# A change to a kernel

A Trainium2 kernel in Tile. Each change is traced through the code before it is run; then its result is given, and at the end why.

## The inputs

From the reference program:

~~~python
D_MODEL = 1024
BATCH = 1
SEQ = 512
DEPTH = 1
CTX_LEN = 256
GRID_W = 64
N_HEADS = 16
N_KV_HEADS = 4
GROUP = N_HEADS // N_KV_HEADS
HEAD_DIM = D_MODEL // N_HEADS
ATTN_WIDTH = N_HEADS * HEAD_DIM
KV_WIDTH = N_KV_HEADS * HEAD_DIM
WINDOW = 128
Q_BLOCK = 128
ROPE_BASE = 10000.0
CONV_WIDTH = D_MODEL
CONV_SIZE = 3
N_EXPERTS = 16
EXPERT_FF = D_MODEL
CAPACITY_FACTOR = 2
N_MOD = 6
IN_WIDTH = ATTN_WIDTH + 2 * KV_WIDTH + 3 * CONV_WIDTH + 2 * D_MODEL
EPS = 1e-6
NEG_INF = -1e30
CHUNK = 64
EXPAND = 2
E_A = EXPAND * D_MODEL // 2
E_B = EXPAND * D_MODEL // 2
A_GROUPS = 8
A_BLOCK = 128
B_GROUPS = 8
CONV_WIDTH_2 = 31
PLE_DIM = 256
NORM_EPS = 1e-6
LN_EPS = 1e-5
N_IN = 3 * E_A + 3 * E_B + 2 * D_MODEL
SPLIT_IDX = [E_A, 2 * E_A, 3 * E_A, 3 * E_A + E_B, 3 * E_A + 2 * E_B,
             3 * E_A + 3 * E_B, 3 * E_A + 3 * E_B + D_MODEL]
_drawn_inputs = setup_inputs
def setup_inputs(seed=0):
    out = dict(first_inputs(seed))
    for name, value in second_inputs(seed + 1).items():
        if name != "x":
            out[name + "_2"] = value
    return out
def setup_inputs(seed=0):
    import zlib
    import numpy as np
    out = dict(_drawn_inputs(seed))
    spreads = {}
    factors = {'ctx': 4.488,
     'b_mod': 2.902,
     'norm1_g': 6.328,
     'attn_sink': 8.0,
     'norm2_g': 28.949,
     'final_norm_g': 2.942,
     'b_in_2': 5.691,
     'a_ln_g_2': 22.746,
     'a_ln_b_2': 56.334,
     'a_bs_2': 8.874,
     'b_conv_b_2': 8.0,
     'b_gn_g_2': 16.178,
     'b_gn_b_2': 43.548,
     'ple_norm_g_2': 38.319,
     'c_ctx': 2.89}
    for name, (base, spread) in spreads.items():
        noise = np.random.default_rng([zlib.crc32(name.encode()), seed]).standard_normal(out[name].shape)
        drawn = base * np.exp(spread * noise) if base else spread * noise
        out[name] = jnp.asarray(drawn.astype(out[name].dtype))
    for name, factor in factors.items():
        out[name] = (out[name] * factor).astype(out[name].dtype)
    return out
~~~

## The kernel

This version passes the check below. Parts that the changes do not touch are left out, as marked.

~~~python
from contextlib import ExitStack
import numpy as np
import concourse.bass as bass
import concourse.tile as tile
from concourse import mybir
from concourse._compat import with_exitstack
F32 = mybir.dt.float32
F32R = mybir.dt.float32r
BF16 = mybir.dt.bfloat16
AF = mybir.ActivationFunctionType
OP = mybir.AluOpType
PSUM = bass.MemoryType.PSUM
T, D, L, HD, NE, CAP = 512, 1024, 256, 64, 16, 64
KT = D // 128
NT = T // 128
NEG = -1e30
def _layout(*parts):
    out, off = {}, 0
    for name, n in parts:
        out[name] = slice(off, off + n)
# ... lines 21 to 23 left out
CL = _layout(("ident", 128), ("sel", 2), ("tok", NT), ("iota", 64),
             ("cos", NT * HD), ("sin", NT * HD), ("mask", 896), ("cmask", 128))
def _constants():
    c = np.zeros((128, CL["total"]), np.float32)
    p = np.arange(128)
    c[:, CL["ident"]] = np.eye(128, dtype=np.float32)
# ... lines 30 to 36 left out
    ang = np.concatenate([ar, ar, ac, ac], -1)
    sgn = np.where((np.arange(64) % 32) < 16, np.float32(-1), np.float32(1))
    c[:, CL["cos"]] = np.cos(ang).reshape(NT, 128, 64).transpose(1, 0, 2).reshape(128, -1)
    c[:, CL["sin"]] = (np.sin(ang) * sgn).reshape(NT, 128, 64).transpose(1, 0, 2).reshape(128, -1)
    q, k = p[:, None], p[None, :]
    prev = np.where(k >= q, 0.0, NEG).astype(np.float32)
    nxt = np.where(k <= q, 0.0, NEG).astype(np.float32)
    z = np.zeros((128, 128), np.float32)
    z2 = np.zeros((128, 256), np.float32)
    c[:, CL["mask"]] = np.concatenate([z2, prev, z, nxt, z2], 1)
    c[:, CL["cmask"]] = ((q // 64) >= (k // 64))
    c[:, CL["iota"]] = np.arange(1, 65)[None]
    return c
@with_exitstack
def tile_two_blocks(ctx: ExitStack, tc: tile.TileContext, a, out):
    nc = tc.nc
    ACT, DVE, PE, POOL, SP = nc.scalar, nc.vector, nc.tensor, nc.gpsimd, nc.sync
    ctx.enter_context(tc.manual_schedule())
    cp = ctx.enter_context(tc.tile_pool(name="cp", bufs=1))
    bp = ctx.enter_context(tc.tile_pool(name="bp", bufs=11))
    wp = ctx.enter_context(tc.tile_pool(name="wp", bufs=2))
    dp = ctx.enter_context(tc.tile_pool(name="dp", bufs=1, space=bass.MemoryType.DRAM))
    def big(name, shape, dt=F32):
        return bp.tile([128] + shape, dt, name=name, tag="B")
    def flat(name):
        v = a[name]
        if len(v.shape) > 1:
            names = " ".join(f"d{i}" for i in range(len(v.shape)))
            v = v.rearrange(f"{names} -> ({names})")
        return v
    def rows(name):
        v = flat(name)
        return v.rearrange("(r p) -> r p", p=128), v.shape[0] // 128
    def brow(name, off, n):
        return bass.AP(tensor=a[name].tensor, offset=a[name].offset + off, ap=[[0, 128], [1, n]])
    kvp = ExitStack()
# ... lines 73 to 80 stand in the diff
        return cur["ps"].tile([128, 1024], F32, name=name, tag="s2", bufs=1)
    nc0 = CL["cos"].start
    cst = cp.tile([128, nc0], F32, name="cst")
    ACT.dma_start(out=cst, in_=a["consts"][:, 0:nc0])
    def C(name):
        s = CL[name]
        return cst[:, s] if s.stop <= nc0 else cst2[:, s.start - nc0:s.stop - nc0]
    ident = C("ident")
    vc = ep.tile([16, 128], F32, name="vc", tag="vc", bufs=1)
    x_d = a["x"][0].rearrange("(t p) d -> p t d", p=128)
    xb = [big(f"x{i}", [2, D]) for i in range(2)]
    cb = big("ctx", [2, D])
    SP.dma_start(out=xb[0], in_=x_d[:, 0:2])
    for i, n in enumerate(("c", "c_ctx")):
        SP.dma_start(out=vc[8 * i:8 * i + 8], in_=rows(n)[0])
    SP.dma_start(out=xb[1], in_=x_d[:, 2:4])
    groups = [["norm1_g", "b_mod", "conv_w", "norm2_g", "b_conv_b_2", "b_gn_g_2", "b_gn_b_2",
               "final_norm_g", "norm_g_2"],
              ["b_in_2", "a_ln_g_2", "a_ln_b_2"]]
    col, used = {}, []
    vt_ = big("vrows", [4, 128])
    vt = [vt_[:, i] for i in range(4)]
    loads = []
    for gi, g in enumerate(groups):
        r = 0
        for n in g:
            v, k = rows(n)
            loads.append((vt[gi][r:r + k], v))
            col[n] = (gi, r)
            r += k
        used.append(r)
    cw_rows, _ = rows("b_conv_w_2")
    c1 = 128 - used[1]
    loads += [(vt[1][used[1]:128], cw_rows[0:c1]), (vt[2], cw_rows[c1:c1 + 128]),
              (vt[3][0:248 - 128 - c1], cw_rows[c1 + 128:248])]
    for d_, v in loads[:2]:
        ACT.dma_start(out=d_, in_=v)
# ... lines 118 to 124 left out
    cols = [cp.tile([128, 128], F32, name=f"cols{gi}") for gi in range(4)]
    def column(name, i, n=1):
        gi, r = col[name]
        return cols[gi][:, r + i:r + i + n]
    def ctap(tap, ct):
        r = tap * 8 + ct
        gi, r = (1, used[1] + r) if r < c1 else ((2, r - c1) if r < c1 + 128 else (3, r - c1 - 128))
        return cols[gi][:, r:r + 1]
# ... lines 133 to 143 left out
    def rstd(dst, src, n, eps):
        DVE.tensor_scalar(dst, src, 1.0 / n, eps, op0=OP.mult, op1=OP.add)
        power(dst)
    zer = ep.tile([1, 512], BF16, name="zer", tag="zer", bufs=1)
    DVE.memset(zer, 0.0)
    def warm(n):
        p_ = bank()
# ... lines 151 to 154 left out
    class Weights:
# ... lines 156 to 159 left out
        def load(self, upto):
            while self.nd <= min(upto, len(self.specs) - 1):
                w, c0 = self.specs[self.nd][:2]
# ... lines 163 to 165 left out
                SP.dma_start(out=raw, in_=w[:, c0:c0 + n].rearrange("(k p) n -> p k n", p=128))
                self.raw[self.nd] = raw
                self.nd += 1
        def begin(self):
# ... lines 170 to 179 left out
            if kind in self.allocs:
                hi, lo = self.allocs[kind](sh)
            else:
                hi = wp.tile([128] + sh, F32R, name="wh", tag="wh")
                lo = wp.tile([128] + sh, F32R, name="wl", tag="wl")
            self.parts[i] = (hi, lo)
            self.load(i + 2)
            return raw, hi, lo
        def steps(self, i, n=4, lo_engine=None):
# ... lines 189 to 191 left out
            def step(j, second):
                if not st:
                    st.extend(self.begin())
                raw, hi, lo = st
                k = raw.shape[1] // n
                ks = slice(k * j, k * j + k)
                if second:
                    (lo_engine or DVE).tensor_tensor(lo[:, ks], raw[:, ks], hi[:, ks].bitcast(F32), op=OP.subtract)
                else:
                    ACT.activation(hi[:, ks], raw[:, ks], AF.Copy)
            return [lambda j=j: step(j // 2, j % 2) for j in range(2 * n)]
        def split(self, upto):
            while self.ns <= min(upto, len(self.specs) - 1):
                for f in self.steps(self.ns):
# ... lines 206 to 214 left out
    class Split:
# ... lines 216 to 221 left out
        def hi(self, k, s=slice(None)):
            return self.h[k // self.per][:, k % self.per, s]
        def lo(self, k, s=slice(None)):
            return self.l[k // self.per][:, k % self.per, s]
        def put(self, k, src, s=slice(None)):
            ACT.activation(self.hi(k, s), src, AF.Copy)
            DVE.tensor_sub(self.lo(k, s), src, self.hi(k, s).bitcast(F32))
    def mm3(ps, ah, al, bh, bl, first, last):
        PE.matmul(ps, ah, bh, start=first, stop=False)
        PE.matmul(ps, ah, bl, start=False, stop=False)
        PE.matmul(ps, al, bh, start=False, stop=last)
    def gemm_ct(ps, w, m, xs, nk=KT):
        wh, wl = w
        ms = slice(m * 128, m * 128 + 128)
        for k in range(nk):
            mm3(ps, wh[:, k, ms], wl[:, k, ms], xs.hi(k), xs.lo(k), k == 0, k == nk - 1)
            yield
    def gemm_tc(ps, w, t, xs, nk=KT):
        wh, wl = w
        ts = slice(t * 128, t * 128 + 128)
        for k in range(nk):
            mm3(ps, xs.hi(k, ts), xs.lo(k, ts), wh[:, k], wl[:, k], k == 0, k == nk - 1)
# ... lines 244 to 248 left out
    class Filler:
        def __init__(self):
            self.q, self.late, self.acc, self.steps = [], [], 0.0, 0
        def add(self, gen):
            self.q.append(gen)
        def defer(self, steps, fn):
            self.late.append([steps, fn])
# ... lines 256 to 262 left out
        def fill(self, n):
            while n > 0 and self.q:
                try:
                    next(self.q[0])
                    n -= 1
                    self.steps -= 1
# ... lines 269 to 271 left out
        def share(self):
            self.acc += self.steps / self.shares if self.steps > 0 else 0
# ... lines 274 to 285 left out
    F = Filler()
    p_ = bank()
    PE.transpose(p_[:, :16], vc, ident[:16, :16])
# ... lines 289 to 293 left out
    def put_cols(gi, n=128):
        p_ = bank()
        PE.transpose(p_[:, :n], vt[gi][:n], ident[:n, :n])
        ACT.activation(cols[gi][:, :n], p_[:, :n], AF.Copy)
    def mod_rows(w, pool, bufs=2):
        p_ = bank("pb", (256,))
        for k in range(KT):
            j = k % 4
            PE.matmul(p_[32 * j:32 * j + 32], sT[:, k, :], w[:, k], start=(k < 4), stop=(k >= 4),
                      tile_position=(0, 32 * j))
        mr = pool.tile([128, 256], F32, name="mr", tag="mr", bufs=bufs)
        ACT.activation(mr, p_, AF.Copy)
        return mr
    def mod_cols(n, mr):
        p_ = bank("pb", (256,))
        c = 2 * n
        for j in range(2):
            PE.matmul(p_[:, 2 * j:2 * j + 2], mr[:, j * 128:j * 128 + 128], C("sel"), start=True, stop=True)
# ... lines 312 to 316 left out
    ct_ = ep.tile([128, 8, 256], F32, name="ctxT", tag="ctxT", bufs=1)
    def src6(t):
        return xb[t // 2][:, t % 2] if t < 4 else cb[:, t - 4]
    def unit(t0, between=lambda: None):
        ACT.activation(ct_[:, 0:4].rearrange("p a b -> p (a b)"), src6(t0), AF.Square, accum_out=ss[:, t0:t0 + 1])
        DVE.tensor_tensor_reduce(ct_[:, 4:8].rearrange("p a b -> p (a b)"), src6(t0 + 1), src6(t0 + 1), 1.0, 0.0,
                                 op0=OP.mult, op1=OP.add, accum_out=ss[:, t0 + 1:t0 + 2])
        rstd(rs[:, t0:t0 + 2], ss[:, t0:t0 + 2], D, 1e-6)
        between()
        DVE.tensor_scalar(src6(t0), src6(t0), rs[:, t0:t0 + 1], None, op0=OP.mult)
        ACT.activation(src6(t0 + 1), src6(t0 + 1), AF.Copy, scale=rs[:, t0 + 1:t0 + 2])
# ... lines 328 to 333 left out
    for g in range(4):
        if g < 3:
            specs.append((w_in, 256 * (g + 1)))
        for c in (1536, 3584, 2560):
            specs.append((w_in, c + 256 * g))
            if len(mods) > 8:
                specs.append(mods.pop(0))
    for j in range(4):
        for p_ in ((w_in, 4608 + 256 * j), (w_pa1, 256 * j), (w_in, 5632 + 256 * j), (w_pc1, 256 * j)):
            specs.append(p_)
            if j in (1, 2):
                specs.append(mods.pop(0))
# ... lines 346 to 360 left out
    DVE.tensor_copy(identr, ident)
    def xT(k):
        p_ = bank()
        for i in range(4):
            PE.transpose(p_[:, i * 128:i * 128 + 128], src6(i)[:, k * 128:k * 128 + 128], ident)
        if k % 2 or k > 3:
            ACT.activation(xt[k // 4][:, k % 4], p_, AF.Copy)
        else:
            DVE.tensor_copy(xt[k // 4][:, k % 4], p_)
    def cT(k):
        p_ = bank("pb", (2, 256))
        for j in range(2):
            for i in range(2):
                PE.transpose(p_[:, j, i * 128:i * 128 + 128],
                             src6(4 + i)[:, (k + j) * 128:(k + j) * 128 + 128], ident)
        ACT.activation(ct_[:, k:k + 2], p_, AF.Copy)
# ... lines 377 to 379 left out
    def gain1(k0):
        ks = slice(k0, k0 + 2)
        DVE.tensor_scalar(ga1[:, ks], modc[:, 8 + k0:10 + k0, :], 1.0, None, op0=OP.add)
        DVE.tensor_mul(ga1[:, ks], ga1[:, ks], column("norm1_g", k0, 2)[:, :, None].to_broadcast([128, 2, 2]))
    full = ep.tile([128, 2, 512], F32, name="full", tag="full", bufs=1)
    nfull = [0]
    def modulated(dst, t_, k, i):
        sc, sh = ga1[:, k, i:i + 1], modc[:, k, i:i + 1]
        l = full[:, nfull[0] % 2, 0:t_.shape[-1]]
        nfull[0] += 1
        ACT.activation(dst.hi(k), t_, AF.Identity, bias=sh, scale=sc)
        DVE.tensor_scalar(l, t_, sc, sh, op0=OP.mult, op1=OP.add)
        DVE.tensor_sub(dst.lo(k), l, dst.hi(k).bitcast(F32))
    kvc = bank2("kvc")
    def open_sums(banks):
        for p_ in banks:
            PE.matmul(p_, zer[:, 0:128], zer, start=True, stop=False)
        return banks
    def kv_mm(acc, w, k, parts=(2, 0, 1)):
        for z, wz in ((0, 0), (0, 1), (1, 0)):
            for part in parts:
                t0, src = ((0, hx), (2, hx), (0, hc))[part]
                for j in range(2):
                    ts = slice((t0 + j) * 128, (t0 + j) * 128 + 128)
                    PE.matmul(acc[part][:, 256 * j:256 * j + 256], (src.lo if z else src.hi)(k, ts), w[wz][:, k],
# ... lines 405 to 416 left out
    m0 = mod_rows(mws[0], ep)
# ... lines 418 to 421 left out
    mod_cols(0, m0)
# ... lines 423 to 425 left out
    st = W.steps(0)
# ... lines 427 to 443 left out
    m0 = mod_rows(mws[1], ep)
# ... lines 445 to 447 left out
    mod_cols(1, m0)
# ... lines 449 to 454 left out
    st1 = W.steps(1)
    unit(4, lambda: [st1.pop(0)() for _ in range(4)])
    for d_, v in loads[2:]:
        POOL.dma_start(out=d_, in_=v)
# ... lines 459 to 466 left out
    m0 = mod_rows(mws[2], ep)
    m1 = mod_rows(mws[6], ep)
    kvs(vacc, wv, 1, (0, 1))
    mod_cols(2, m0)
# ... lines 471 to 478 left out
    m0 = mod_rows(mws[3], ep)
    m1 = mod_rows(mws[7], ep)
    kvs(kacc, wk, 2, (0, 1, 2))
    mod_cols(3, m0)
# ... lines 483 to 488 left out
    pe_.close()
    kv = kvp.enter_context(tc.tile_pool(name="kv", bufs=1, reuse_waits="tile"))
    sp = pa.enter_context(tc.tile_pool(name="spA", bufs=2, reuse_waits="tile"))
    def rope(ps, t0):
        r = sp.tile([128, 2, 4, 64], F32, name="rope", tag="rope", bufs=1)
        s = sp.tile([128, 2, 4, 64], F32, name="ropes", tag="ropes", bufs=1)
        pv = ps.rearrange("p t (h d) -> p t h d", d=64)
        cs = C("cos").rearrange("p (t d) -> p t d", d=64)[:, t0:t0 + 2, None, :].to_broadcast([128, 2, 4, 64])
        DVE.tensor_mul(r, pv, cs)
        sn = C("sin").rearrange("p (t h z f) -> p t h z f", h=2, z=2, f=16)
        p5 = ps.rearrange("p t (q h z f) -> p t q h z f", h=2, z=2, f=16)
# ... lines 500 to 506 left out
    kT = [kv.tile([128, 2, 768], F32R, name=f"kT{g}", tag=f"kT{g}") for g in range(4)]
    V = kv.tile([128, 6, 256], F32, name="V", tag="V")
    def k_post(part):
# ... lines 510 to 514 left out
        ACT.activation(s8[:, :, 0], k8, AF.Copy)
        DVE.tensor_sub(s8[:, :, 1], k8, s8[:, :, 0].bitcast(F32))
        return kst
    def k_T(part, kst):
        for g in range(4):
# ... lines 520 to 523 left out
            dst = kT[g][:, :, part * 256:part * 256 + 256].rearrange("p z (j q) -> p z j q", j=2)
            ACT.activation(dst, p_.bitcast(F32), AF.Copy)
# ... lines 526 to 531 left out
    W.split(2)
    kst[1] = k_post(1)
    kvs(vacc, wv, 3, (0, 1, 2))
    kst[2] = k_post(2)
    for part in range(3):
        ACT.activation(V[:, 2 * part:2 * part + 2, :], vacc[part], AF.Copy)
    W.load(3)
    sink8 = cp.tile([128, 16], F32, name="sink8")
    DVE.tensor_scalar(sink8, sink, 8.0, None, op0=OP.mult)
    oT = [big(f"oT{i}", [4, 512]) for i in range(2)]
    yT = [big(f"yT{i}", [4, 512]) for i in range(2)]
    qTs = {}
    qdone = [-1]
    lead = [5]
    def ahead(nxt, step):
        if nxt and step >= lead[0]:
            nxt.pop(0)()
    def q_group(g):
        i, w = nextw()
        nxt = W.steps(i + 1)
        qT = big("qT", [4, 512], F32R)
        qTs[g] = qT
        def q_T(tp, qst):
            for hp in range(2):
                p_ = bank("pT", (2, 2, 128), F32R)
                for hh in range(2):
                    for j in range(2):
                        PE.transpose(p_[:, hh, j, :], qst[:, j, 2 * hp + hh].rearrange("p a d -> p (a d)"), identr)
                dst = qT[:, 2 * hp:2 * hp + 2, tp * 256:tp * 256 + 256].rearrange("p i (j q) -> p i j q", j=2)
                ACT.activation(dst, p_.bitcast(F32), AF.Copy)
            if tp:
                qdone[0] = g
        for tp in range(2):
            pq = bank("pq", (2, 256))
            for j in range(2):
                for s, _ in enumerate(gemm_tc(pq[:, j], w, 2 * tp + j, hx)):
                    ahead(nxt, 8 * tp + 4 * j + s)
# ... lines 569 to 576 stand in the diff
        nxt = W.steps(i + 1)
        hooks = hooks or {}
        for m in range(2):
            p_ = bank()
            for s, _ in enumerate(gemm_ct(p_, w, m, xs)):
                ahead(nxt, 8 * m + s)
                for h in hooks.get(8 * m + s, ()):
                    h()
                yield
            post(m, p_)
    WIDE = [(t, h) for h in range(2) for t in range(NT)]
    DEEP = [(0, 0), (1, 0), (0, 1), (1, 1), (2, 0), (2, 1), (3, 0), (3, 1)]
    def tc512(xs, post, order, hooks=None, cut=False, split=True):
        ws, ps = {}, {}
        hooks = hooks or {}
        nxt = []
        for u, (t, h) in enumerate(order):
            if h not in ws:
                i, ws[h] = nextw()
                assert not nxt
                nxt = W.steps(i + 1) if split or not h else []
            pieces = 2 if cut and t == NT - 1 else 1
            if t not in ps:
                ps[t] = [bank() for c in range(pieces)]
            ts = slice(t * 128, t * 128 + 128)
            for c in range(pieces):
                cs = slice(c * 256, c * 256 + 256) if pieces > 1 else slice(0, 512)
                p_ = ps[t][c][:, 0:cs.stop - cs.start]
                for kk in range(4):
                    k = 4 * h + kk
                    mm3(p_, xs.hi(k, ts), xs.lo(k, ts), ws[h][0][:, kk, cs], ws[h][1][:, kk, cs], k == 0,
                        k == KT - 1)
                    if not c:
                        if nxt and (order is WIDE or u > 0 or kk):
                            r = 2 if order is DEEP and 1 not in ws else 1
                            for f in nxt[:r]:
                                f()
                            nxt = nxt[r:]
                        for f in hooks.get(4 * u + kk, ()):
# ... lines 616 to 618 left out
    def mod_hooks(h, dst, add, after):
        w = []
        def step(k):
            if not w:
                w.append(nextw()[1])
            sc = sT[:, 4 * h + k, 0:1]
            if h or k or add:
                DVE.scalar_tensor_tensor(dst, w[0][:, k], sc, dst, op0=OP.mult, op1=OP.add)
            else:
                DVE.tensor_scalar(dst, w[0][:, k], sc, None, op0=OP.mult)
# ... lines 629 to 631 left out
        return hooks
    bmp = cp.tile([128, 32], F32, name="bmp")
    for i, (n, o) in enumerate((("b_mod", 3072), ("b_mod", 4096), ("norm2_g", 0))):
        v_ = bass.AP(tensor=a[n].tensor, offset=a[n].offset + o, ap=[[2, 128], [256, 4], [1, 2]])
        POOL.dma_start(out=bmp[:, 8 * i:8 * i + 8].rearrange("p (q k) -> p q k", k=2), in_=v_)
    def mod_columns(c, acc_):
        p_ = bank("pb", (4,))
        for j in range(4):
            cs = slice(256 * (j // 2) + j % 2, 256 * (j // 2) + 256, 2)
            PE.matmul(p_[:, j:j + 1], acc_[:, cs], onec, start=True, stop=True)
        DVE.tensor_add(modd[:, c - 24:c - 20], p_, bmp[:, c - 24:c - 20])
    def conv_posts(j):
        zt = []
        def post_u(m, p_):
            if not m:
                zt.append(sp.tile([128, 2, 514], F32, name="zs", tag="zs", bufs=1))
                DVE.memset(zt[0][:, :, 0:1], 0.0)
                DVE.memset(zt[0][:, :, 513:514], 0.0)
            zs = zt[0]
            ACT.activation(zs[:, m, 1:513], p_, AF.Copy)
        def post_c(m, p_):
            zs = zt[0]
            ct = 2 * j + m
            y = yT[ct // 4][:, ct % 4]
            DVE.tensor_mul(zs[:, m, 1:513], p_, zs[:, m, 1:513])
            DVE.tensor_scalar(y, zs[:, m, 0:512], column("conv_w", ct), None, op0=OP.mult)
            for tap in (1, 2):
                DVE.scalar_tensor_tensor(y, zs[:, m, tap:tap + 512], column("conv_w", 8 * tap + ct), y,
                                         op0=OP.mult, op1=OP.add)
        def post_b(m, p_):
            y = yT[(2 * j + m) // 4][:, (2 * j + m) % 4]
            DVE.tensor_mul(y, p_, y)
        return post_u, post_c, post_b
    class Block:
        def __init__(self, g, b):
            self.g, self.b = g, b
# ... lines 668 to 701 stand in the diff
            DVE.tensor_add(e4, sink[:, 4 * g:4 * g + 4], self.m4)
            ACT.activation(e4, e4, AF.Exp)
            DVE.tensor_add(sm, sm, e4)
            DVE.reciprocal(sm, sm)
            for i in range(4):
                DVE.tensor_scalar(self.P[i][:, :self.n], self.P[i][:, :self.n], sm[:, i:i + 1], None, op0=OP.mult)
# ... lines 708 to 714 stand in the diff
            if not kk:
                self.po = bank("po", (2, 128))
            g, vi = self.g, self.keys[kk]
            for h in range(2):
                PE.matmul(self.po[64 * h:64 * h + 64], V[:, vi, g * 64:g * 64 + 64], self.pt[kk][:, :, h, :],
                          start=(kk == 0), stop=(kk == self.nk - 1), tile_position=(0, 64 * h))
            if kk == self.nk - 1:
                ACT.activation(oT[g // 2][:, 2 * (g % 2):2 * (g % 2) + 2, self.b * 128:self.b * 128 + 128], self.po,
                               AF.Copy)
        def values(self, c):
            if c % 2:
                return
            for kk in (c - 2, c - 1):
                if kk >= 0:
                    self.value(kk)
            for kk in (c, c + 1):
                if kk < self.nk:
                    self.turn(kk)
        def late(self):
            if self.nk == 5:
                self.value(4)
    def order():
        n = 0
        for g in range(4):
            if g < 3:
                yield q_group(g + 1)
            for post in conv_posts(g):
                hooks = {}
                if n < 8:
                    if n % 2 == 0:
                        macc = sp.tile([128, 512], F32, name="macc", tag="macc", bufs=1)
                    hooks = mod_hooks(n % 2, macc, False, lambda c=24 + 2 * (n - 1), m=macc: mod_columns(c, m))
# ... lines 747 to 752 stand in the diff
    F.run(q_group(0))
    for it in todo:
        F.add(it)
    blocks = [Block(g, b) for g in range(4) for b in range(4)] + [None]
    older = old = None
    F.steps, F.shares = 16 * len(todo), 10 * len(blocks)
    for n, new in enumerate(blocks):
        if new:
# ... lines 761 to 768 stand in the diff
            if not i and older:
                older.late()
            if old:
                old.values(i)
            F.share()
        older, old = old, new
    if older:
        older.late()
    F.drain()
    F.flush()
    pa.close()
    kvp.close()
    gp = ctx.enter_context(tc.tile_pool(name="gp", bufs=1, reuse_waits="tile"))
    pq2 = ExitStack()
    bp2 = pq2.enter_context(tc.tile_pool(name="bp2", bufs=7, reuse_waits="tile"))
    tp = pq2.enter_context(tc.tile_pool(name="tp", bufs=4, reuse_waits="tile"))
    pb = ExitStack()
    cur["ps"] = pb.enter_context(tc.tile_pool(name="psB", bufs=8, space=PSUM, reuse_waits="tile"))
    def big2(name, shape, dt=F32):
        return bp2.tile([128] + shape, dt, name=name, tag="B2")
    def tmp(name="t", shape=(512,), dt=F32):
        return tp.tile([128] + list(shape), dt, name=name, tag="t")
    one = gp.tile([128, 128], F32, name="one")
    DVE.memset(one, 1.0)
    def gate_start(tag, off):
        g_ = gp.tile([128, D], F32, name=tag, tag=tag)
        DVE.memset(g_, 0.0)
        ACT.dma_start(out=g_[0:1], in_=bass.AP(tensor=a["b_mod"].tensor, offset=a["b_mod"].offset + off,
                                               ap=[[0, 1], [1, D]]))
        return g_
    def gate_row(dst):
        p_ = bank()
        PE.matmul(p_, one, dst, start=True, stop=True)
        ACT.activation(dst, p_, AF.Copy)
    os_ = Split("os", 512, big2)
    ys_ = Split("ys", 512)
    mg_ = []
    def bigm(name, shape, dt):
        mg_.append(0)
# ... lines 808 to 819 left out
    def eload(tags):
        for tag in tags.split():
            i = len(etiles)
            if i < len(elist) and not (tag == "wr" and i >= len(elist) - 14):
                w, k, nc_ = elist[i]
                if tag == "X":
# ... lines 826 to 829 left out
                    etiles.append((t_, tag))
# ... lines 831 to 835 left out
                etiles.append(([t_[:, j] for j in range(k)], tag))
# ... lines 837 to 865 left out
    def xrow(t, s=slice(None)):
        return xr[t // 2][:, t % 2, s]
    def half(n):
        return slice(n * 512, n * 512 + 512)
    def dcol(k):
        return slice(256 * (k // 2) + k % 2, 256 * (k // 2) + 256, 2)
    ga2 = cp.tile([128, 8], F32, name="ga2")
    DVE.tensor_scalar(ga2, modd[:, 8:16], 1.0, None, op0=OP.add)
# ... lines 874 to 876 left out
    def router_prep():
        p_ = bank("pb", (16,))
        for k in range(KT):
            PE.matmul(p_, sh2[:, k:k + 1].to_broadcast([128, 128]), wr_[:, k], start=(k == 0), stop=(k == KT - 1))
        DVE.tensor_scalar(rb, p_, -1.0, None, op0=OP.mult)
        DVE.scalar_tensor_tensor(wr_, wr_, -1.0, ga2[:, :, None].to_broadcast([128, KT, 16]), op0=OP.mult, op1=OP.mult)
    aff = gp.tile([128, NT, 32], F32, name="aff")
    DVE.memset(aff, 0.0)
    DVE.tensor_copy(aff[:, :, 16], C("tok"))
# ... lines 886 to 897 left out
    DVE.tensor_scalar(tri, C("mask")[:, 256:384], 0.0, None, op0=OP.is_equal)
    DVE.memset(ones, 1.0)
    def small(name, n):
        return cp.tile([128, n], F32, name=name, tag=name, bufs=2)
# ... lines 902 to 905 left out
    def half_T(t, n):
        p_ = bank("pT", (4, 128))
        for i in range(4):
            PE.transpose(p_[:, i], xrow(t, dcol(4 * n + i)), ident)
        xTs[t] = tmp("xT", (4, 128))
        late = n and t == NT - 1
        for sq in (late, not late):
            if sq:
                ACT.activation(tops, xrow(t, half(n)), AF.Square, accum_out=sq1[:, t, n:n + 1])
            else:
                ACT.activation(xTs[t], p_, AF.Copy)
# ... lines 917 to 930 left out
    def logit(t):
        l = lg[:, t]
        DVE.tensor_add(l, l, pls[t])
        DVE.scalar_tensor_tensor(l, l, s1(t), rb, op0=OP.mult, op1=OP.add)
        mxs[t] = mx = small("mx", 2)
        DVE.tensor_reduce(mx[:, 0:1], l, axis=mybir.AxisListType.X, op=OP.min)
        ACT.activation(l, l, AF.Exp, bias=mx[:, 0:1], scale=-1.0, accum_out=mx[:, 1:2])
    def soft(t):
        sm = mxs[t][:, 1:2]
        DVE.reciprocal(sm, sm)
        DVE.tensor_scalar(aff[:, t, :16], lg[:, t], sm, None, op0=OP.mult)
# ... lines 942 to 949 left out
    def pw_T():
        for k in range(2):
            p_ = bank("pT", (NT, 128))
            for t in range(NT):
                PE.transpose(p_[:, t], pw["p"][:, 0, t * 256 + k * 128:t * 256 + k * 128 + 128], ident)
            ACT.activation(pw["p"][:, 1, k * 512:k * 512 + 512], p_.rearrange("p a b -> p (a b)"), AF.Copy)
    def pw_tile(i):
        t, n = i // 2, i % 2
        p_ = bank("pw")
# ... lines 959 to 962 left out
        if t == 3:
            o = tops if n else affT
            ACT.activation(o, p_, AF.Copy)
            POOL.dma_start(out=pw_d[:, t, half(n)], in_=o)
        else:
            o = pw["p"][:, 0] if t == 2 else xe[:, t].rearrange("p k c -> p (k c)")
            ACT.activation(o[:, half(n)], p_, AF.Copy)
# ... lines 970 to 972 left out
    sums = {}
    def out_quarter(u, n, h, hooks):
        i, w = nextw()
        nxt = W.steps(i + 1) if u < 3 else []
        for t in range(NT):
            ts = slice(t * 128, t * 128 + 128)
            if not h:
                sums[n, t] = bank()
            for kk in range(4):
                k = 4 * h + kk
                mm3(sums[n, t], mg.hi(k, ts), mg.lo(k, ts), w[0][:, kk], w[1][:, kk], k == 0, k == KT - 1)
# ... lines 984 to 986 left out
                for f in hooks.get(16 * u + 4 * t + kk, ()):
# ... lines 988 to 1018 left out
    PE.transpose(pt, aff.rearrange("p t c -> p (t c)"), ident)
    run(gpw)
    pb.close()
    pc = ExitStack()
    psC = pc.enter_context(tc.tile_pool(name="psC", bufs=2, space=PSUM, reuse_waits="tile"))
    cur["ps"] = psC
    def bank3(name):
        return psC.tile([128, 2, 512], F32, name=name, tag="s2", bufs=3)
# ... lines 1027 to 1030 left out
        DVE.max(out=m8, in_=a0)
# ... lines 1032 to 1052 left out
    PE.transpose(rt[:, 0, 0:16], thr.to_broadcast([16, 128]), ident[:16, :16])
# ... lines 1054 to 1057 left out
    PE.matmul(cnt, tri, ge, start=True, stop=False)
# ... lines 1059 to 1063 left out
    DVE.tensor_tensor(pp, ge, cnt, op=OP.mult)
    post = gp.tile([128, NT, 32], F32, name="post", tag="post")
    DVE.tensor_tensor(post[:, :, 0:16], pp[:, :, 0:16], pp[:, :, 16:32], op=OP.add)
# ... lines 1067 to 1070 left out
    def onehot(p):
        Gu[p] = tmp("Gu", (NT, 128))
        DVE.tensor_tensor(Gu[p].rearrange("p t (e s) -> p t e s", e=2),
                          C("iota")[:, None, None, :].to_broadcast([128, NT, 2, 64]),
# ... lines 1075 to 1079 left out
    def gather(*ks):
        for k in ks:
# ... lines 1082 to 1084 left out
            ACT.activation(xe[:, 0, k], p_, AF.Identity, bias=sh2[:, k:k + 1], scale=ga2[:, k:k + 1])
# ... lines 1086 to 1088 left out
    def gates(p):
        p_ = bank("pg", (18,))
# ... lines 1091 to 1095 left out
        for e in range(2):
            es = slice(64 * e, 64 * e + 64)
            DVE.tensor_copy(gt_[es, p:p + 1], p_[es, 2 * p + e:2 * p + e + 1])
        if p:
# ... lines 1100 to 1102 left out
            ACT.activation(r, r, AF.Copy, scale=sl[:, p:p + 1])
    def slots(p, n):
        r = xe[:, p % 2].rearrange("p k c -> p (k c)")
        p_ = bank("pg", (4, 128))
        for i in range(4):
            PE.transpose(p_[:, i], r[:, dcol(4 * n + i)], ident)
        for i in range(4):
            k = 4 * n + i
            DVE.tensor_scalar(xe[:, p % 2, k], p_[:, i], ga2[:, k:k + 1], sh2[:, k:k + 1], op0=OP.mult, op1=OP.add)
    GT = []
    def slots_T(p):
        if not p:
            GT.append(big2("GT", [4, 512], F32R))
        p_ = bank("pg", (512,))
        for t in range(NT):
            PE.transpose(p_[:, t * 128:t * 128 + 128], Gu[p][:, t], ident)
        ACT.activation(GT[0][:, p % 4], p_, AF.Copy)
    def pair_gemm(ps, i0, lhs, side=()):
        for q in range(4):
# ... lines 1122 to 1124 left out
            for kk in range(2):
                k = 2 * q + kk
                for n in range(2):
                    for e in range(2):
                        PE.matmul(ps[64 * e:64 * e + 64, n], lhs(k, e), tiles[e][kk][:, n * 512:n * 512 + 512],
                                  start=(k == 0), stop=(k == KT - 1), tile_position=(0, 64 * e))
# ... lines 1131 to 1135 left out
        p_ = bank("pg")
# ... lines 1137 to 1147 left out
    def put_y(p, py, ns=(0, 1)):
        yt = {}
        for n in ns:
            yt[n] = tmp("yt")
            DVE.scalar_tensor_tensor(yt[n], py[n] if type(py) is list else py[:, n], gt_[:, p:p + 1], g2b[:, half(n)], op0=OP.mult, op1=OP.mult)
            ACT.activation(ybuf[p][:, 0, half(n)], yt[n], AF.Copy)
# ... lines 1154 to 1158 left out
    def xrow2(t, s=slice(None)):
        return xf[t // 2][:, t % 2, s]
    def x2_half(t, n, tile_):
        combine_half(7, t, n)
        DVE.tensor_mul(xrow2(t, half(n)), xrow(t, half(n)), fng[:, half(n)])
        for i, row in enumerate((xrow, xrow2)):
            ACT.activation(tile_("sqx"), row(t, half(n)), AF.Square, scale=D ** -0.5,
                           accum_out=sq4[:, t, n, i:i + 1])
# ... lines 1167 to 1185 left out
    for p in range(8):
# ... lines 1187 to 1205 left out
        for n in range(2):
            p_ = bank("pg", (4, 128))
            for i in range(4):
                PE.transpose(p_[:, i], hb[:, 0, dcol(4 * n + i)], ident)
            d_ = hb[:, 1, n * 512:n * 512 + 512].rearrange("p (a b) -> p a b", b=128)
            if n:
                DVE.tensor_copy(d_, p_)
            else:
                ACT.activation(d_, p_, AF.Copy)
# ... lines 1215 to 1224 left out
        py = bank3("py")
# ... lines 1226 to 1234 left out
        py = [py[:, 0], bank3("py1")[:, 0]]
# ... lines 1236 to 1238 left out
        DVE.tensor_scalar(strip, ident, 0.0, None, op0=OP.mult)
        for z in range(2):
            DVE.tensor_scalar(strip[:, 31 + 32 * z:32 + 32 * z], ident[:, 0:1], 0.0, 1.0 / 128, op0=OP.mult, op1=OP.add)
        DVE.tensor_add(rsel, ident[0:64, 0:8], ident[0:64, 32:40])
        DVE.tensor_scalar(cmat, ident, -1.0 / 128, None, op0=OP.add)
        ybuf[p] = big("yb", [2, D], F32R)
        for n in range(2):
            for q, (k0, nk) in enumerate(lasts[n]):
# ... lines 1247 to 1254 left out
                for k in range(k0, k0 + nk):
                    for e in range(2):
                        PE.matmul(py[n][64 * e:64 * e + 64], hlhs(k, e), tiles[e][k - k0], start=(k == 0),
                                  stop=(k == KT - 1), tile_position=(0, 64 * e))
            if n:
                ylast = hb[:, 0, half(1)]
                DVE.scalar_tensor_tensor(ylast, py[1], gt_[:, p:p + 1], g2b[:, half(1)], op0=OP.mult, op1=OP.mult)
            else:
                put_y(p, py, [n])
    pc.close()
    pq2.close()
    cv = ctx.enter_context(tc.tile_pool(name="cv", bufs=9, reuse_waits="tile"))
    bp3 = ctx.enter_context(tc.tile_pool(name="bp3", bufs=4, reuse_waits="tile"))
    tq = ctx.enter_context(tc.tile_pool(name="tq", bufs=3, reuse_waits="tile"))
    cur["ps"] = ctx.enter_context(tc.tile_pool(name="psD", bufs=8, space=PSUM, reuse_waits="tile"))
# ... lines 1270 to 1277 left out
    def v_chunk(j):
        i, w = nextw()
        nxt = W.steps(i + 1)
        for tp_ in range(2):
# ... lines 1282 to 1286 left out
            d_ = v[tp_][:, :, 256 * j:256 * j + 256]
            DVE.tensor_add(d_, p_, bvb[:, 256 * j:256 * j + 256][:, None, :].to_broadcast([128, 2, 256]))
            ACT.activation(d_, d_, AF.Gelu_apprx_tanh)
# ... lines 1290 to 1293 left out
    def x2_stats(t):
        DVE.scalar_tensor_tensor(ae[:, t, 0:1], sq4[:, t, 0, 0:1], 1e-6, sq4[:, t, 1, 0:1], op0=OP.add, op1=OP.add)
        DVE.tensor_add(ae[:, t, 1:2], sq4[:, t, 0, 1:2], sq4[:, t, 1, 1:2])
        DVE.scalar_tensor_tensor(ae[:, t, 1:2], ae[:, t, 0:1], 1e-6, ae[:, t, 1:2], op0=OP.mult, op1=OP.add)
        power(ae[:, t])
    def x2_diag(t):
        DVE.tensor_scalar(dg[:, t], ident, ae[:, t, 1:2], None, op0=OP.mult)
    def xf_row(t):
        ACT.activation(xrow2(t), xrow2(t), AF.Copy, scale=ae[:, t, 0:1])
    w0 = W.steps(0)
# ... lines 1304 to 1307 left out
    def h2_T(t, k):
        if not t:
            hT[k] = bank("hT", (NT, 128))
        PE.matmul(hT[k][:, t], xrow2(t, slice(k * 128, k * 128 + 128)), dg[:, t], start=True, stop=True)
    def h2_put(k):
        p_ = hT.pop(k).rearrange("p a b -> p (a b)")
        g_ = column("norm_g_2", k)
        ACT.activation(h2.hi(k), p_, AF.Copy, scale=g_)
        DVE.scalar_tensor_tensor(h2.lo(k), p_, g_, h2.hi(k).bitcast(F32), op0=OP.mult, op1=OP.subtract)
# ... lines 1317 to 1338 left out
    def first_chunk(post):
        i, (wh, wl) = 0, W.parts[0]
        ci[0] = 1
        ps = [bank() for m in range(2)]
        nxt = W.steps(1)
        for k in range(KT):
            if k == 6:
                W.parts.pop(0)
            for z, (w_, x_) in enumerate(((wh, h2.hi), (wl, h2.hi), (wh, h2.lo))):
                for m in range(2):
                    PE.matmul(ps[m], w_[:, k, m * 128:m * 128 + 128], x_(k), start=(k == 0 and z == 0),
# ... lines 1350 to 1360 left out
        for m in range(2):
            post(m, ps[m])
# ... lines 1363 to 1372 left out
    def spatial_T(n):
        p_ = bank("pT", (4, 128))
        for g in range(4):
            PE.transpose(p_[:, g], wsb[:, 0, 4 * n + g], ident)
        ACT.activation(wsT[:, 0, 4 * n:4 * n + 4], p_, AF.Copy)
    def spatial_bias(n):
        p2 = bank("pT", (4, 128))
        PE.matmul(p2, one, wsT[:, 0, 4 * n:4 * n + 4], start=True, stop=True)
        for g in range(4):
            DVE.scalar_tensor_tensor(wsT[:, 1, 4 * n + g], p2[:, g], column("a_ln_b_2", 4 * n + g),
                                     wsb[:, 1, 4 * n + g], op0=OP.mult, op1=OP.add)
# ... lines 1384 to 1400 left out
    cin, co = {}, {}
    gsp = gp.tile([128, 2, 512], F32R, name="gsp", tag="g2b")
    def gn_split(src):
        ACT.activation(gsp[:, 0], src, AF.Copy)
        POOL.tensor_tensor(gsp[:, 1], src, gsp[:, 0].bitcast(F32), op=OP.subtract)
    def conv_tap(ct, k):
        def f():
            if k == 0:
                co[ct] = cv.tile([128, 512], F32, name="co", tag="cv")
                DVE.tensor_scalar(co[ct], cin[ct][:, 0:512], ctap(0, ct), column("b_conv_b_2", ct), op0=OP.mult,
                                  op1=OP.add)
            else:
                DVE.scalar_tensor_tensor(co[ct], cin[ct][:, k:k + 512], ctap(k, ct), co[ct], op0=OP.mult, op1=OP.add)
        return f
    def gn_center(ct):
        p_ = bank()
# ... lines 1417 to 1420 left out
        ACT.activation(co[ct], p_, AF.Copy)
# ... lines 1422 to 1427 left out
    def gn_steps(ct):
        return [lambda: gn_split(co[ct]), lambda: gn_center(ct), lambda: gn_split(sqs.pop(ct)), lambda: gn_var(ct)]
    def conv_bg(ct):
        gn = dict(zip((2, 7, 11, 16), gn_steps(ct - 1))) if ct else {}
        for k in range(31):
            BG.append([conv_tap(ct, k), gn.get(k)])
    for j in range(4):
        sg = {}
        def post_g(m, p_):
            sg[m] = tm("sg")
            ACT.activation(sg[m], p_, AF.Sigmoid, bias=column("b_in_2", (AG0 // 128) + 2 * j + m))
        def post_ab(m, p_):
# ... lines 1440 to 1442 left out
            DVE.scalar_tensor_tensor(cin[ct][:, 30:542], p_, column("b_in_2", (AB0 // 128) + ct), sg[m], op0=OP.add,
                                     op1=OP.mult)
# ... lines 1445 to 1459 left out
    def v_shift():
        DVE.scalar_tensor_tensor(vr[:, 1], mv[:, :, 0], -1.0, vr[:, 0], op0=OP.mult, op1=OP.mult)
    def v_norm(t):
        r = v[t // 2][:, t % 2]
        ACT.activation(r, r, AF.Identity, bias=vr[:, 1, t:t + 1], scale=vr[:, 0, t:t + 1])
# ... lines 1465 to 1475 left out
    for j in range(4):
        def post_u(m, p_):
            ct = 2 * j + m
            ACT.activation(ug[:, ct % 4], p_, AF.Gelu_apprx_tanh, bias=column("b_in_2", ct))
        def mixed(m):
# ... lines 1481 to 1487 left out
            DVE.scalar_tensor_tensor(tv, pm, column("a_ln_g_2", ct),
                                     wsT[:, 1, ct][:, None, :].to_broadcast([128, 4, 128]), op0=OP.mult, op1=OP.add)
            DVE.tensor_mul(u_, u_, t_)
        def post_z(m, p_):
            ct = 2 * j + m
            t_ = tm()
            ACT.activation(t_, p_, AF.Silu, bias=column("b_in_2", (ZA0 // 128) + ct))
# ... lines 1495 to 1499 left out
    for j in range(4):
        def post_ga(m, p_):
            ct = 2 * j + m
            ACT.activation(ma[ct // 4][:, ct % 4], p_, AF.Sigmoid, bias=column("b_in_2", (GA0 // 128) + ct))
# ... lines 1504 to 1509 left out
    for j in range(4):
        def post_gb(m, p_):
            ct = 2 * j + m
            ACT.activation(gb[ct // 4][:, ct % 4], p_, AF.Sigmoid, bias=column("b_in_2", (GB0 // 128) + ct))
# ... lines 1514 to 1516 left out
    def gn_rstd():
        rv = tm("rv")[0:64]
        DVE.tensor_scalar(rv, pvar[:64], 1e-5, None, op0=OP.add)
        ACT.activation(rv, rv, AF.Sqrt)
        DVE.reciprocal(rv, rv)
        ACT.activation(rvs, rv, AF.Copy)
# ... lines 1523 to 1527 left out
    for j in range(4):
        def hn(m):
# ... lines 1530 to 1532 left out
            DVE.tensor_mul(co[ct], pr, co[ct])
            ACT.activation(co[ct], co[ct], AF.Silu, bias=column("b_gn_b_2", ct), scale=column("b_gn_g_2", ct))
        def post_zb(m, p_):
            ct = 2 * j + m
            t_ = tm()
            ACT.activation(t_, p_, AF.Silu, bias=column("b_in_2", (ZB0 // 128) + ct))
            DVE.tensor_mul(t_, t_, co[ct])
# ... lines 1540 to 1559 left out
    def norm3(t):
        r = rr[:, t:t + 1]
        DVE.scalar_tensor_tensor(r, sq2[:, t, 0:1], 1e-6, sq2[:, t, 1:2], op0=OP.add, op1=OP.add)
        power(r)
        x3r[t] = [cv.tile([128, 512], F32, name="x3r", tag="cv") for _ in range(2)]
        for n in range(2):
            DVE.scalar_tensor_tensor(x3r[t][n], xrow2(t, half(n)), r, plg[:, half(n)], op0=OP.mult, op1=OP.mult)
    def put_x3(t):
        ts = slice(t * 128, t * 128 + 128)
        for n in range(2):
            p_ = bank("pT", (4, 128))
            for i in range(4):
                PE.transpose(p_[:, i], x3r[t][n][:, i * 128:i * 128 + 128], ident)
            ACT.activation(x4.h[n][:, :, ts], p_, AF.Copy)
            DVE.tensor_sub(x4.l[n][:, :, ts], p_, x4.h[n][:, :, ts].bitcast(F32))
    def post_x3(n, t, cs, p_):
        DVE.tensor_add(xrow2(t, half(n)), p_, xrow2(t, half(n)))
        ACT.activation(tm("jk"), xrow2(t, half(n)), AF.Square, scale=D ** -0.5, accum_out=sq2[:, t, n:n + 1])
# ... lines 1578 to 1593 left out
    def square_x4(t, cs, i):
        ACT.activation(tm("jk")[:, 0:cs.stop - cs.start], xrow2(t, cs), AF.Square, scale=D ** -0.5,
                       accum_out=sq3[:, t, i:i + 1])
    def finish(t):
        r = rr[:, t:t + 1]
        DVE.scalar_tensor_tensor(r, sq3[:, t, 0:1], 1e-6, sq3[:, t, 1:2], op0=OP.add, op1=OP.add)
# ... lines 1600 to 1602 left out
        DVE.scalar_tensor_tensor(xrow2(t, half(1)), xrow2(t, half(1)), r, fgb[:, half(1)], op0=OP.mult, op1=OP.mult)
        SP.dma_start(out=out_d[:, t, half(1)], in_=xrow2(t, half(1)))
        ACT.activation(xrow2(t, half(0)), xrow2(t, half(0)), AF.Copy, scale=r)
# ... lines 1606 to 1611 left out
    def post_x4b(t, cs, p_):
        cs = slice(512 + cs.start, 512 + cs.stop)
# ... lines 1614 to 1619 left out
        elif cs.stop < D:
            finish(t - 1)
            add_x4(t, cs, t_)
        else:
            square_x4(t, slice(512, 768), 1)
# ... lines 1625 to 1647 left out
~~~

## The check

Each version is built for the chip and then run in the instruction-level simulator with its race detector on. The run must end, and the outputs must be finite and agree with the reference within bounds. A version can fail by a data race, a semaphore race, a deadlock, NaN or inf, wrong values, a read of memory that it has not written, or a refusal by the build. The simulator fills memory that was never written with NaN and refuses most reads of bytes that still belong to an earlier tile. Tile gives a tile its slot at its first write; tiles of one tag take their slots in the order in which the code first writes them, while other ready work may be reordered; a deadlock over slots is found when the kernel is built. The race detector takes semaphore waits and drains, with what follows from them, as order. Queue order serves between TensorE's matmuls and transposes, except in the row-tile case below; on another engine it does not order a compute instruction's write after an earlier compute instruction's read, whatever the distance. It also counts as data races, when nothing orders them, two engines on one PSUM bank and 32-partition quadrant, reads included; two matmuls from different row tiles of one tiling mode into one bank and quadrant; and two Pool instructions in which different Q7 cores both read or both write the same 16 partitions, the cores being counted from each operand's start partition. A wait on an engine's compute instruction covers its earlier compute instructions. Most reads of SBUF or PSUM bytes last written under another tensor's name are refused, padding included.

## Change 1, to the kernel above

~~~diff
--- before.py
+++ after.py
@@ -73,8 +73,8 @@
     pe_ = ExitStack()
     ep = pe_.enter_context(tc.tile_pool(name="ep", bufs=6))
     pa = ExitStack()
-    psA = pa.enter_context(tc.tile_pool(name="psA", bufs=6, space=PSUM))
-    cur = {"ps": psA}
+    pz = ExitStack()
+    cur = {"ps": pz.enter_context(tc.tile_pool(name="psA", bufs=6, space=PSUM, reuse_waits="tile"))}
     def bank(name="pb", shape=(512,), dt=F32):
         return cur["ps"].tile([128] + list(shape), dt, name=name, tag="b")
     def bank2(name="s2"):
@@ -569,8 +569,10 @@
                     yield
             qr = rope(pq, 2 * tp)
             qst = sp.tile([128, 2, 4, 2, 64], F32R, name="qst", tag="qst", bufs=1)
-            ACT.activation(qst[:, :, :, 0, :], qr, AF.Copy)
-            F.defer(2, lambda qst=qst, qr=qr: DVE.tensor_sub(qst[:, :, :, 1, :], qr, qst[:, :, :, 0, :].bitcast(F32)))
+            q4 = qst.rearrange("p j (u i) a d -> p (j u) (i a) d", i=2)
+            q2 = qr.rearrange("p j (u i) d -> p (j u) i d", i=2)
+            ACT.activation(q4[:, :, 0::3], q2, AF.Copy)
+            F.defer(2, lambda q4=q4, q2=q2: DVE.tensor_sub(q4[:, :, 1:3], q2, q4[:, :, 0::3].bitcast(F32)))
             F.defer(9, lambda tp=tp, qst=qst: q_T(tp, qst))
     def ct_chunk(xs, post, hooks=None):
         i, w = nextw()
@@ -668,34 +670,49 @@
             self.kb = kb = [t for t in (b - 1, b, b + 1) if 0 <= t < NT]
             self.nl = nl = len(kb) * 128
             self.n = n = nl + 256
-            if b == NT - 1:
-                self.lo, self.co, self.s0, self.mask = 256, 0, 0, C("mask")[:, 0:512]
-                self.keys = [4, 5] + kb
+            self.full = len(kb) == 3
+            if self.full:
+                self.cols = [(128, 512, 128, 256), (1024, 768, 768, 0)]
+            elif not b:
+                self.cols = [(0, 256, 0, 384), (1024, 1280, 1024, 384)]
             else:
-                self.lo, self.co, self.s0 = 512 - nl, 512, 512 - nl
-                self.mask = C("mask")[:, 896 - n:]
-                self.keys = kb + [4, 5]
+                self.cols = [(256, 0, 0, 0), (1280, 1024, 1024, 0)]
+            self.keys = [4, 5] + kb if b == NT - 1 else kb + [4, 5]
             self.P, self.pt, self.nk = [], {}, n // 128
-        def scores(self, i):
-            g, kb, nl, n, lo, co = self.g, self.kb, self.nl, self.n, self.lo, self.co
-            if not i:
+        def scores(self, u):
+            g, kb, nl, n = self.g, self.kb, self.nl, self.n
+            if not u:
                 self.m4 = sp.tile([128, 4], F32, name="m4", tag="m4")
                 self.sm = sp.tile([128, 4], F32, name="sm", tag="sm")
             m4, sm = self.m4, self.sm
-            s2 = bank2()
-            q = qTs[g][:, i, self.b * 128:self.b * 128 + 128]
-            for z in range(2):
-                PE.matmul(s2[:, lo:lo + nl], q, kT[g][:, z, kb[0] * 128:kb[0] * 128 + nl], start=(z == 0),
-                          stop=(z == 1))
-            for z in range(2):
-                PE.matmul(s2[:, co:co + 256], q, kT[g][:, z, 512:768], start=(z == 0), stop=(z == 1))
-            p_ = sp.tile([128, 640], F32, name="P", tag="P", bufs=8)
-            self.P.append(p_)
-            DVE.tensor_tensor_reduce(p_[:, :n], s2[:, self.s0:self.s0 + n], self.mask, 1.0,
-                                     sink8[:, 4 * g + i:4 * g + i + 1], op0=OP.add, op1=OP.max,
-                                     accum_out=m4[:, i:i + 1])
-            DVE.tensor_scalar(m4[:, i:i + 1], m4[:, i:i + 1], -0.125, None, op0=OP.mult)
-            ACT.activation(p_[:, :n], p_[:, :n], AF.Exp, bias=m4[:, i:i + 1], scale=0.125, accum_out=sm[:, i:i + 1])
+            s3 = cur["ps"].tile([128, 1536], F32, name="s3", tag="s3", bufs=1)
+            ks = (slice(kb[0] * 128, kb[0] * 128 + nl), slice(512, 768))
+            def product(i, c, z):
+                q = qTs[g][:, 2 * u + i, self.b * 128:self.b * 128 + 128]
+                c0, k_ = self.cols[i][c], ks[c]
+                d_ = s3[:, c0:c0 + k_.stop - k_.start]
+                if z:
+                    r = slice(64 * i, 64 * i + 64)
+                    PE.matmul(d_, q[r], kT[g][r, 1, k_], start=False, stop=True, tile_position=(64 * i, 0))
+                else:
+                    PE.matmul(d_, q, kT[g][:, 0, k_], start=True, stop=False)
+            if self.full:
+                steps = ((0, 0, 0), (0, 1, 0), (1, 0, 0), (0, 1, 1), (1, 0, 1), (1, 1, 0), (0, 0, 1), (1, 1, 1))
+            else:
+                steps = [(i, c, z) for c in range(2) for z in range(2) for i in range(2)]
+            for st_ in steps:
+                product(*st_)
+            for i in range(2):
+                h = 2 * u + i
+                s0, m0 = self.cols[i][2:]
+                p_ = sp.tile([128, 640], F32, name="P", tag="P", bufs=8)
+                self.P.append(p_)
+                DVE.tensor_tensor_reduce(p_[:, :n], s3[:, s0:s0 + n], C("mask")[:, m0:m0 + n], 1.0,
+                                         sink8[:, 4 * g + h:4 * g + h + 1], op0=OP.add, op1=OP.max,
+                                         accum_out=m4[:, h:h + 1])
+                DVE.tensor_scalar(m4[:, h:h + 1], m4[:, h:h + 1], -0.125, None, op0=OP.mult)
+                ACT.activation(p_[:, :n], p_[:, :n], AF.Exp, bias=m4[:, h:h + 1], scale=0.125,
+                               accum_out=sm[:, h:h + 1])
         def normalize(self):
             g, sm = self.g, self.sm
             e4 = sp.tile([128, 4], F32, name="e4", tag="e4")
@@ -708,7 +725,8 @@
         def turn(self, kk):
             p_ = bank("pT", (4, 128))
             for i in range(4):
-                PE.transpose(p_[:, i, :], self.P[i][:, kk * 128:kk * 128 + 128], ident)
+                c = (kk + 2) % 5 if self.full and i % 2 else kk
+                PE.transpose(p_[:, i, :], self.P[i][:, c * 128:c * 128 + 128], ident)
             self.pt[kk] = sp.tile([128, 2, 2, 128], F32, name="PT", tag="PT", bufs=4)
             ACT.activation(self.pt[kk], p_.rearrange("p (i h) q -> p i h q", h=2), AF.Copy)
         def value(self, kk):
@@ -747,6 +765,8 @@
                 yield ct_chunk(hx, post, hooks)
                 n += 1
     todo = list(order())
+    pz.close()
+    cur["ps"] = pa.enter_context(tc.tile_pool(name="psQ", bufs=5, space=PSUM, reuse_waits="tile"))
     F.defer(6, lambda: k_T(0, kst[0]))
     F.defer(13, lambda: k_T(1, kst[1]))
     F.defer(20, lambda: k_T(2, kst[2]))
@@ -761,8 +781,8 @@
             while qdone[0] < new.g:
                 F.fill(1)
         for i in range(5):
-            if new and i < 4:
-                new.scores(i)
+            if new and i in (0, 2):
+                new.scores(i // 2)
             F.share()
             if new and i == 3:
                 new.normalize()
~~~

### Trace

1. The diff, hunk by hunk.
- Hunk 1: `psA` (bufs=6) moves onto its own stack `pz` and gains `reuse_waits="tile"`. It holds tags `b` and `s2`.
- Hunk 2: `qst` is written through the view `q4`, from the view `q2` of `qr`. The high part goes to slots `0::3` and the low part to slots `1:3`.
- Hunk 3: `Block` gains `full`, `cols` and a new `keys`. `scores(u)` handles two heads in a new PSUM tile `s3` [128, 1536], with half-K matmuls at `tile_position=(64 * i, 0)`.
- Hunk 4: `turn` rotates the column block for odd heads of full blocks.
- Hunk 5: `pz.close()`, then a new pool `psQ` (bufs=5).
- Hunk 6: `scores` is called at i = 0 and i = 2.

2. Hunks 1 and 5, space and lifetime. `psA` needs 6 banks for `b` and 2 for `s2`, 8 in all. `psQ` needs 5 for `b` and 3 for `s3`, since 1536 × 4 B = 6144 B = 3 banks. That is also 8, usable once `psA` is closed. Is a `psA` tile read after the close? `vacc` is read by the `V` copies and `kacc` by `k_post`, both before it. `list(order())` creates the generators and runs none of them, so `q_group`, `ct_chunk`, `k_T` and `mod_columns` call `bank()` later and draw from `psQ`. Lines 526 to 531 are left out. `bank2` has no printed caller after the switch. Does tag `b` deadlock with 5 slots? The printed users are `pq`, the `ct_chunk` bank, `po` of the old and older blocks, and `pT`. `pq` and the `ct_chunk` bank are freed by `rope` and `post`, `pT` by the copy that follows it. `late()` finishes `older.po` before `old.values(0)`, and the new `po` is first written in `values(2)`. The long-lived holders number about two, under five.

3. Hunk 2, layout. The index `(i a)` runs 0..3. Slot 0 is head 0 with a=0, slot 1 head 0 with a=1, slot 2 head 1 with a=0, slot 3 head 1 with a=1. `0::3` selects slots 0 and 3, which take hi of head 0 and hi of head 1. `1:3` selects slots 1 and 2, which take lo of head 0 and lo of head 1. All four slots are written before the deferred `q_T` at step 9. After the transpose an even head has hi on partitions 0-63 and lo on 64-127, and an odd head has the reverse. The access patterns are [128, 4, 2, 64], three free dims. The merge `(j u)` has strides 512 and 256 and is regular.

4. Arithmetic of `product`. With z=0 all 128 rows multiply `kT[g][:, 0]`. With z=1 rows `64 * i` onward multiply, and those are the hi rows for either parity by step 3. This gives (qh+ql)·kh + qh·kl if plane 0 holds kh on both halves and plane 1 holds kl on both halves. The lines of `k_T` before its copy into `kT` (520 to 523) are left out. The destination view `p z (j q)` has z as a free index over all 128 partitions, which fits that layout. Both operands are sliced by the same `r`, so the row position matches their start partition.

5. Columns for a full block (b = 1, 2; nl = 384, n = 640). Head 0 local goes to 128..512 in bank 0, and head 0 context to 512..768 in bank 1. Head 1 context goes to 768..1024 in bank 1, and head 1 local to 1024..1408 in bank 2. No matmul crosses a bank. Head 0 reads 128..768 with mask 256..896, which is prev, z, nxt, z2, the order local then context. Head 1 reads 768..1408 with mask 0..640, which is z2, prev, z, nxt, the order context then local. Every column read is written.

6. Columns for the edge blocks (n = 512). For b = 0, head 0 has local 0..256 and context 256..512, and head 1 has 1024..1280 and 1280..1536. Mask 384..896 is z, nxt, z2, right for keys [0, 1, 4, 5]. For b = 3, context comes first at 0 and 1024, and local at 256 and 1280. Mask 0..512 is z2, prev, z, matching keys [4, 5, 2, 3].

7. Written-bits. The Trainium skill, PSUM — Partial Sum Buffer, states that a `start` matmul clears the bits of the whole bank on the quadrants it writes. For edge blocks the order in bank 0 is c0 z0 (start), c0 z1, c1 z0 (start), c1 z1. Each group ends before the next start, and bank 2 follows the same order. For full blocks bank 1 is shared, and its order is (0,1,0) start, (0,1,1) end, (1,1,0) start, (1,1,1) end. Head 0's context sum is complete when the second start clears bits, and its data stay. Banks 0 and 2 hold one group each. No sum is overwritten.

8. Row tiles in one bank. The same page states that different row tiles may not access one bank at once, and that it is up to software to ensure synchronization between them. In edge blocks row tile 0 writes bank 0 only and row tile 64 writes bank 2 only. In full blocks bank 1 receives `(0, 1, 1)` from row tile 0 at position 3 of `steps`, and `(1, 1, 1)` from row tile 64 at position 7. Both are 64-row matmuls with a 128-partition output, so the tiling mode, the bank and all four quadrants are the same. They write disjoint columns of one tile, 512..768 and 768..1024.

9. What lies between those two? The instructions are `(1,0,1)`, `(1,1,0)` and `(0,0,1)`. `(1,1,0)` is a full-array matmul into bank 1. It follows `(0,1,1)` in the queue and precedes `(1,1,1)`, and each of those pairs is of different tiling modes, where queue order serves. On the array a 128-row matmul occupies both row halves, so the sequence was evidently placed as a separator. The check names semaphore waits and drains as order, and excepts pairs across row tiles from queue order. No wait or drain is written among the eight matmuls, and Tile gives two TensorE instructions queue order only. Whether order passes through a full-mode matmul is something the Trainium skill does not say. By the rule as stated, the pair `(0,1,1)` and `(1,1,1)` is unordered, first at block g = 0, b = 1, u = 0.

10. Across calls, `s3` has `bufs=1`. The next call's first write waits for the release of the tile, which depends on both `tensor_tensor_reduce` reads, and those waited on the matmuls. That semaphore chain orders one call's row tiles against the next. The DVE reads and the PE writes of bank 1 are two engines within one tensor, which Tile serializes.

11. Hunk 4. For an odd head of a full block P holds c4, c5, l0, l1, l2, while `keys` is l0, l1, l2, 4, 5. kk = 0..4 maps to c = 2, 3, 4, 0, 1, which is correct.

12. Hunk 6. `scores(0)` at i = 0 and `scores(1)` at i = 2 append heads 0..3 to `self.P` before `normalize` at i = 3. Tag `P` has 8 slots and 4 tiles per block. The slots reused at i = 0 belong to the block two back, whose last `turn` ran in the previous trip, so no cycle forms.

13. Weighing. Space, columns, masks, bits and slots close. The open finding is the pair of 64-row matmuls from different row tiles into bank 1 in full blocks, separated only by queue order through `(1,1,0)`. It occurs on every schedule. If the detector accepts the full-array matmul as a separator, the version passes. By the stated rule the forecast is a PSUM bank conflict reported as a data race.

Verdict before the run: it fails with a data race (chance of passing: 45 in 100).

### Result

The version failed with a data race.

~~~text
PsumBankConflict: PSUM bank conflict (core 0): PE WRITE(s3_1304) and the earlier PE WRITE(s3_1304) both use PSUM bank 6, partitions 0-31, and nothing orders them: the earlier instruction is PE instruction #768 and engine PE is only synchronized with PE instructions through #726. PSUM collision: two Tensor Engine matmuls from different row tiles (stationary operands at SBUF partitions 0 and 64, tiling mode 64x128) write the same PSUM bank quadrant (partitions 0-127 and 0-127) without ordering. The PE array runs different row tiles of one tiling mode concurrently; on trn2 this is NRT error 1004 (PSUM_COLLISION) at 4 or more fp32 columns per matmul and silently wrong sums at 1-2 columns.
Prior Instruction I-1308 :  PE Matmult out=[dt.float32@s3_1304_set+512:[[1536, 128], [1, 256]]] in=[dt.float32r@kT0_682_set+1280:[[1536, 64], [1, 256]], dt.float32r@qT_853_set+128:[[2048, 64], [1, 128]]] start_tensor_calc=False stop_tensor_calc=True tile_size=(64, 128) tile_position=(0, 0) 
Current Instruction I-1312 :  PE Matmult out=[dt.float32@s3_1304_set+768:[[1536, 128], [1, 256]]] in=[dt.float32r@kT0_682_set+99584:[[1536, 64], [1, 256]], dt.float32r@qT_853_set+131712:[[2048, 64], [1, 128]]] start_tensor_calc=False stop_tensor_calc=True tile_size=(64, 128) tile_position=(64, 0)  update:S[PE_49]+=23
~~~

## Trying a fix

Steps 8 and 9 found it: I-1308 is `(0, 1, 1)` at columns 512..768, row tile 0, and I-1312 is `(1, 1, 1)` at 768..1024, row tile 64, both in bank 6. Bank 1 of `s3` needs at most one row tile; a full-array `(0, 1, 1)` supplies that.

~~~diff
--- before.py
+++ after.py
@@ -692,9 +692,9 @@
                 c0, k_ = self.cols[i][c], ks[c]
                 d_ = s3[:, c0:c0 + k_.stop - k_.start]
-                if z:
+                if z and (i or not c or not self.full):
                     r = slice(64 * i, 64 * i + 64)
                     PE.matmul(d_, q[r], kT[g][r, 1, k_], start=False, stop=True, tile_position=(64 * i, 0))
                 else:
-                    PE.matmul(d_, q, kT[g][:, 0, k_], start=True, stop=False)
+                    PE.matmul(d_, q, kT[g][:, z, k_], start=(z == 0), stop=(z == 1))
             if self.full:
                 steps = ((0, 0, 0), (0, 1, 0), (1, 0, 0), (0, 1, 1), (1, 0, 1), (1, 1, 0), (0, 0, 1), (1, 1, 1))
~~~

Bank 0 of `s3` then sees only row tile 0, banks 1 and 2 only row tile 64, in every block; full-array matmuls differ in tiling mode, so queue order serves. The patched product is the one the original kernel computed for an even head, and no tile grows. The run stopped in the first full block, so a later race or wrong values, from odd heads or left-out `kT` lines, may still show. That risk looks modest. Chance of passing: 83 in 100.

The patched version passed the check.

The run confirms that with `(0, 1, 1)` on the full array no unordered pair remains for the check; the patched version was not run on a chip. The patch cures the fault: no bank of `s3` is written by two row tiles. It gives up one half-row product per call of `scores` in full blocks, and with it the chance of `(0, 1, 1)` running beside `(1, 0, 1)`. `(0, 0, 1)` and `(1, 1, 1)` stay tiled.

## Why change 1 failed

The rule comes from the message and from the Trainium skill, PSUM — Partial Sum Buffer: different row tiles may not write one bank at once, and software must synchronise them. Before the change every score matmul used all 128 rows, so queue order served. The checker gave the full-array `(1, 1, 0)` between the two no credit. The skill measures such collisions on the chip; whether a full-array matmul in between prevents one was not run.

The trace in hindsight. Step 8 decided it: it found `(0, 1, 1)` at position 3 and `(1, 1, 1)` at position 7. Step 9 placed the first case at g = 0, b = 1, u = 0, which the tensor name `kT0` and the offsets confirm.

The result settles the doubt of steps 9 and 13 for the checker only: `(1, 1, 0)` does not count as a separator. Step 2 rested on left-out lines for the reads of `kacc`, and step 4 for the layout of `kT`. Step 2's list of the printed users of tag `b` is also incomplete: `mod_columns` takes a bank too, held until the `DVE.tensor_add` that follows its matmuls. The patched version keeps the pool switch, the order of `steps` and the tiled local products, and it passed, so the check found no second fault behind the first.

To carry over. When a change splits matmuls into row tiles with `tile_position`, map each tiled output's columns to its 2 KiB bank and look for two row tiles of one tiling mode that share a bank and a 32-partition quadrant with no semaphore wait or drain to order them. Disjoint columns do not separate them, and the check did not accept a full-array matmul issued between them as order.
